# A change to a kernel

A Trainium2 kernel in raw Bass. Each change is traced through the code before it is run; then its result is given, and at the end why.

## The inputs

From the reference program:

~~~python
D_MODEL = 1024
BATCH = 1
SEQ = 256
DEPTH = 2
MIX_WIDTH = D_MODEL
ATT_WIDTH = MIX_WIDTH // 2
FOURIER_WIDTH = MIX_WIDTH - ATT_WIDTH
N_HEADS = 8
HEAD_DIM = ATT_WIDTH // (2 * N_HEADS)
V_HEAD_DIM = 2 * HEAD_DIM
N_FGROUPS = 4
FGROUP_DIM = FOURIER_WIDTH // N_FGROUPS
IN_COLS = 3 * ATT_WIDTH + FOURIER_WIDTH
D_FF = ((8 * D_MODEL + 3 * 256 - 1) // (3 * 256)) * 256
Q_BLOCK = 128
LN_EPS = 1e-5
SUBLN_EPS = 1e-5
ALPHA = (2.0 * DEPTH) ** 0.25
BETA = (8.0 * DEPTH) ** -0.25
LAMBDA_STD = 0.1
DEPTH_2 = 1
N_ATTN_HEADS = 8
HEAD_DIM_2 = 64
ATTN_WIDTH = N_ATTN_HEADS * HEAD_DIM_2
N_CONV_GROUPS = 8
CONV_GROUP_DIM = 64
CONV_WIDTH = N_CONV_GROUPS * CONV_GROUP_DIM
CONV_KSIZE = 3
D_FF_2 = 2816
N_SUBLAYERS = 3
N_MOD = 3
EPS = 1e-6
FFN_RES_WEIGHT = 0.5
MIX_IN_WIDTH = 3 * CONV_WIDTH + 3 * ATTN_WIDTH + 2 * D_MODEL
_drawn_inputs = setup_inputs
def setup_inputs(seed=0):
    out = dict(first_inputs(seed))
    for name, value in second_inputs(seed + 1).items():
        if name != "x":
            out[name + "_2"] = value
    return out
def setup_inputs(seed=0):
    import zlib
    import numpy as np
    out = dict(_drawn_inputs(seed))
    spreads = {}
    factors = {'ln_in_g': 4.515,
     'ln_in_b': 3.253,
     'lam_params': 4.548,
     'subln_g': 8.0,
     'b_f': 8.0,
     'ln1_g': 3.511,
     'ln1_b': 3.409,
     'ln2_g': 3.604,
     'ln2_b': 3.498,
     'norm1_g_2': 8.0,
     'norm2_g_2': 7.262,
     'b_merge_2': 8.0,
     'norm3_g_2': 64.0,
     'final_g_2': 7.961,
     'w_attn_out_2': 3.144}
    for name, (base, spread) in spreads.items():
        noise = np.random.default_rng([zlib.crc32(name.encode()), seed]).standard_normal(out[name].shape)
        drawn = base * np.exp(spread * noise) if base else spread * noise
        out[name] = __import__('jax').numpy.asarray(drawn.astype(out[name].dtype))
    for name, factor in factors.items():
        out[name] = (out[name] * factor).astype(out[name].dtype)
    return out
~~~

## The kernel

This version passes the check below. Parts that the changes do not touch are left out, as marked.

~~~python
import math
from contextlib import ExitStack
import numpy as np
import concourse.bass as bass
from concourse import mybir
F32 = mybir.dt.float32
F32R = mybir.dt.float32r
ALU = mybir.AluOpType
ACT = mybir.ActivationFunctionType
AX_X = mybir.AxisListType.X
P = 128
S = 256
D = 1024
KT = D // P
DEPTH = 2
HEADS = 8
ATT = 512
HD = 32
VD = 64
GROUPS = 4
FF = 2816
FT = FF // (2 * P)
# ... lines 23 to 30 left out
MODS = 3 * KT
SHIFT_SCALE = 2 * KT
HALF = 512
# ... lines 34 to 39 left out
LNI_G, LNI_B, C_COL, B_ADA, NORM_G, B_MERGE, CONV_W = 0, 8, 16, 24, 96, 120, 136
COMMON_COLS = CONV_W + 12
IDENT, TRI, ONES, MASK, DFT_S, DFT_C, DIST, Q_SCALE = 0, 128, 256, 384, 768, 1024, 1280, 1792
# ... lines 43 to 48 left out
def fused_blocks(nc, x, stream, ada, w_f, layer_params, common_params, rows, consts32, out):
    with ExitStack() as ctx:
        def sb(name, shape, dt=F32):
            return ctx.enter_context(nc.sbuf_tensor(name, shape, dt))
        def sem(name):
            return ctx.enter_context(nc.semaphore(name))
# ... lines 55 to 61 left out
        x_full = sb("x_full", [P, 4, S])
# ... lines 63 to 72 left out
        cp = sb("cp", [P, COMMON_COLS])
        c_act = sb("c_act", [P, KT])
        mods = sb("mods", [P, 72])
# ... lines 76 to 81 left out
        work = sb("work", [P, WORK])
# ... lines 83 to 88 left out
        gate_act = view(2 * S)
        hidden = view(2 * S)
# ... lines 91 to 108 left out
        lam_prod = view(2 * HD)
        v_at = used[0]
        v_s = view(2 * ATT).rearrange("p (m n) -> p m n", m=2)
        used[0] = v_at
# ... lines 113 to 118 stand in the diff
        gate_b = view(4 * S).rearrange("p (k n) -> p k n", k=4)
        gate_c = view(4 * S).rearrange("p (k n) -> p k n", k=4)
# ... lines 121 to 132 left out
        ident = c32[:, IDENT:IDENT + P]
        tri = c32[:, TRI:TRI + P]
        ones = c32[:, ONES:ONES + P]
# ... lines 136 to 156 left out
        B = [banks[:, i, :] for i in range(8)]
        GATE, UP = banks[:, 0:2, :], banks[:, 2:4, :]
# ... lines 159 to 166 stand in the diff
        chunk_done = sem("chunk_done")
        consts_landed = sem("consts_landed")
# ... lines 169 to 177 left out
        gate_rows_landed = sem("gate_rows_landed")
        final_row_landed = sem("final_row_landed")
# ... lines 180 to 185 stand in the diff
        gates_kept = sem("gates_kept")
        gate_sums_kept = sem("gate_sums_kept")
# ... lines 188 to 192 left out
        summed = sem("summed")
# ... lines 194 to 214 left out
        first_full_ready = sem("first_full_ready")
# ... lines 216 to 220 left out
        gate_ready = sem("gate_ready")
        up_rest_kept = sem("up_rest_kept")
        up_ready = sem("up_ready")
        silu_done = sem("silu_done")
# ... lines 225 to 287 left out
        def back(n):
            return n if n < 2 * DEPTH else n - 1
        def half_of(n, m):
            return 2 * n + m if n not in (4, 5) else 4 + n + 2 * m
# ... lines 292 to 299 stand in the diff
        FFN1_T = DEPTH * LAYER_CHUNKS // SLOTS
        assert LAYER_CHUNKS % SLOTS == 0 and (3 * FT) % SLOTS == 0
# ... lines 302 to 304 left out
        def _(sp):
            for b in range(4):
                sp.dma_start(h[:, b // 2, b % 2 * HALF:(b % 2 + 1) * HALF],
                             x[b // 2 * P:(b // 2 + 1) * P, b % 2 * HALF:(b % 2 + 1) * HALF]).then_inc(x_landed[b], 16)
# ... lines 309 to 323 left out
            for b in range(4):
                sp.wait_ge(out_ready, b + 1)
                sp.dma_start(out[b // 2 * P:(b // 2 + 1) * P, b % 2 * HALF:(b % 2 + 1) * HALF],
                             z[:, b // 2, b % 2 * HALF:(b % 2 + 1) * HALF]).then_inc(stored, 16)
            sp.wait_ge(stored, 64)
        @block.gpsimd
        def _(pool):
# ... lines 331 to 392 left out
            pool.wait_ge(h_ready, 4 * (2 * DEPTH) + 4)
# ... lines 394 to 399 left out
        def _(pe):
# ... lines 401 to 427 left out
            def high_row(n, k):
                if k == 0:
                    pe.wait_ge(first_hi_ready, back(n) + 1)
                elif k < CASTS:
                    pe.wait_ge(x_hi_ready, (CASTS - 1) * back(n) + k)
                else:
                    pe.wait_ge(last_hi_ready, (KT - CASTS) * back(n) + k - CASTS + 1)
            def low_row(n, k):
                pe.wait_ge(x_ready, 8 * back(n) + k + 1)
            def split_projection(t, j, pair):
                pe.wait_ge(lo_ready, 3 * t + (j + 1))
                wh, wl = chunk(w_hi, j % SLOTS, KT), chunk(w_lo, j % SLOTS, KT)
                for k in range(KT):
                    for n in range(2):
                        cols = slice(n * P, (n + 1) * P)
                        nc.tensor.matmul(pair[:, n, :], wh[:, k, cols], x_parts[:, k, :, :].rearrange("p a n -> p (a n)"),
                                         start=k == 0, stop=False, skip_group_check=True)
                        last = nc.tensor.matmul(pair[:, n, 0:S], wl[:, k, cols], x_hi[:, k, :], start=False,
# ... lines 446 to 453 stand in the diff
                    high_row(n_in, k)
                    for part in (wh, wl):
                        for n in range(2):
                            nc.tensor.matmul(pair[:, n, 0:S], part[:, k, n * P:(n + 1) * P], x_hi[:, k, :],
                                             start=k == 0 and part is wh, stop=False, skip_group_check=True)
                    low_row(n_in, k)
                    for n in range(2):
                        last = nc.tensor.matmul(pair[:, n, S:2 * S], wh[:, k, n * P:(n + 1) * P], x_lo[:, k, :],
                                                start=False, stop=k == KT - 1, skip_group_check=True)
                last.then_inc(chunk_done, 1)
            def second_projection(t, j, pair):
                wh, wl = chunk(w_hi, j % SLOTS, KT), chunk(w_lo, j % SLOTS, KT)
                pe.wait_ge(hi_ready, 3 * t + (j + 1))
                for k in range(KT):
                    for n in range(2):
                        nc.tensor.matmul(pair[:, n, :], wh[:, k, n * P:(n + 1) * P],
                                         x_parts[:, k, :, :].rearrange("p a n -> p (a n)"), start=k == 0, stop=False,
                                         skip_group_check=True)
# ... lines 472 to 524 left out
            def last_to_residual(n, t, j, sources, before=lambda k: None, between=lambda: None, spare=None):
# ... lines 526 to 537 left out
                pe.wait_ge(left_added, HALVED.index(n) + 1)
                to_residual(t, j, sources[0], False, banks=(3,), part=right, done=chunk_done)
                to_residual(t, j + 1, sources[1], False, banks=(3,), stop=True, part=right, done=chunk_done)
            def transposes(n):
                for b in range(4) if n in FIRST_Z else (0, 2, 1, 3):
# ... lines 543 to 549 left out
                    for k in range(4 * c, 4 * c + 4):
                        if m == 1 and k in (0, 2, 4):
                            pe.wait_ge(z_ready, made + k // 2 + 1)
                        last = nc.tensor.transpose(XT[k // 2][:, k % 2 * S + m * P:k % 2 * S + (m + 1) * P],
                                                   z[:, m, k * P:(k + 1) * P], ident)
# ... lines 555 to 561 stand in the diff
                pe.wait_ge(hid_ready, step + 1)
                to_residual(t, j, (hid_hi, hid_lo, (0, 1)), first, done=chunk_done)
            def last_downs(n, t, j, step):
                def between():
                    pe.wait_ge(hid_ready, step + 2)
                    if n in HALVED:
                        pe.wait_ge(gate_ready, step + 2)
                pe.wait_ge(hid_ready, step + 1)
                last_to_residual(n, t, j, ((hid_hi, hid_lo, (0, 1)), (hid_hi2, hid_lo2, (0, 1))), between=between,
                                 spare=B[0] if n in HALVED else None)
            def ffn(t, j, f, n_in, with_ada):
                def gate_up(t, j, i):
                    pe.wait_ge(gate_ready, FT * f + i)
                    split_projection(t, j, GATE)
# ... lines 576 to 591 stand in the diff
            def sum_gates(f, pair, free=lambda c: None):
                for c in range(2):
                    free(c)
                    at = SHIFT_SCALE * P + c * HALF
                    nc.tensor.matmul(pair[c][:, :], ones, ada_acc[:, at:at + HALF], start=True, stop=True)\
# ... lines 597 to 607 stand in the diff
                    nc.tensor.matmul(B[0][:, 0:P], ones_r[:, :], ones_r[:, :], start=True, stop=True,
                                     skip_group_check=True)
            warm_up(30)
            pe.wait_ge(ident_landed, 16)
            for l in range(DEPTH):
# ... lines 613 to 634 left out
                def values(h):
                    pe.wait_ge(aT_ready, 8 * l + (h + 1))
                    bank = B[2 + h // 4]
                    for m in range(2):
                        at = m * S + h % 4 * VD
                        for kk in range(2):
                            last = nc.tensor.matmul(bank[:, at:at + VD], aT_s[:, h % 2, kk, m * P:(m + 1) * P],
                                                    v_s[:, kk, h * VD:(h + 1) * VD], start=kk == 0, stop=kk == 1,
                                                    skip_group_check=True)
                    last.then_inc(o_done, 1)
                def fourier_tables(l, pair):
                    pe.wait_ge(consts_landed, 16)
                    pe.wait_ge(wf_landed, 16 * DEPTH)
# ... lines 648 to 655 left out
                def fourier_features(f):
                    pe.wait_ge(folded_ready, 4 * l + 2 * f + 2)
                    for g in (2 * f, 2 * f + 1):
                        for c in range(2):
                            at = (2 * (g % 2) + c) * P
                            last = nc.tensor.matmul(B[f][:, at:at + P], folded[:, c, g, :],
                                                    tables[:, c, g * P:(g + 1) * P], start=True, stop=True,
                                                    skip_group_check=True)
# ... lines 664 to 675 left out
                def transpose_o(f):
                    pe.wait_ge(on_ready, 2 * l + (f + 1))
                    for e in range(2):
                        for m in range(2):
                            last = nc.tensor.transpose(B[2 + f][:, e * S + m * P:e * S + (m + 1) * P],
                                                       on_s[:, f, m, e * P:(e + 1) * P], ident)
# ... lines 682 to 686 left out
                        pe.wait_ge(mix_a_ready, 2 * l + (k // 2 + 1))
                def mixed_row(i, tile, banks=range(4)):
# ... lines 689 to 707 stand in the diff
                transpose_a(0)
                projection(t, Q1, B[0], x_hi, x_lo, ks=range(6, 8))
# ... lines 710 to 756 left out
                if l > 0:
                    sum_gates(l - 1, B[0:2])
# ... lines 759 to 761 left out
                if l > 0:
                    pe.wait_ge(gate_sums_kept, 2 * l)
# ... lines 764 to 774 stand in the diff
            def z_scores(p):
                if p >= 1:
# ... lines 777 to 785 left out
            def remainders(h):
# ... lines 787 to 792 left out
                for i, part in enumerate((soft_hi[h % 2], soft_lo[h % 2])):
                    nc.tensor.matmul(bank[:, 0:384], tri_r[:, :], part, start=i == 0, stop=False,
                                     skip_group_check=True)
                    last = nc.tensor.matmul(bank[:, P:S], ones_r[:, :], part[:, S:S + P], start=False, stop=i == 1,
                                            skip_group_check=True)
                last.then_inc(rem_done, 1)
            def values2(p):
# ... lines 800 to 802 left out
                for i, (cols, moving) in enumerate(((slice(0, S), slice(0, S)), (slice(P, S), slice(S, S + P)))):
                    for u in range(2):
# ... lines 805 to 807 left out
                        last = nc.tensor.matmul(bank[u * VD:(u + 1) * VD, cols], v_mix[:, i, h * VD:(h + 1) * VD],
                                                log_a[:, h % 4, moving], start=i == 0, stop=i == 1,
# ... lines 810 to 818 stand in the diff
                    pe.wait_ge(proj_evac, EV + j - 3)
                elif 6 <= j < 12:
# ... lines 821 to 867 left out
        def _(act):
            def split(t, j, first=False):
                act.wait_ge(raw_landed[j % SLOTS], landed(t, j))
                if not first:
                    act.wait_ge(chunk_done, 3 * t + (j - 2))
                nc.scalar.activation(w_hi[j % SLOTS][:, :], raw[j % SLOTS][:, :], ACT.Copy).then_inc(hi_ready, 1)
            def split_half(t, j, half):
                cols = slice(half * (CH // 2), (half + 1) * (CH // 2))
                if half == 0:
                    act.wait_ge(raw_landed[j % SLOTS], landed(t, j))
                    act.wait_ge(chunk_done, 3 * t + (j - 2))
                last = nc.scalar.activation(w_hi[j % SLOTS][:, cols], raw[j % SLOTS][:, cols], ACT.Copy)
                if half == 1:
                    last.then_inc(hi_ready, 1)
            def input_full(n, gain, shift, ks=range(KT)):
                for k in ks:
                    act.wait_ge(transposed, 4 * back(n) + k // 2 + 1)
# ... lines 885 to 889 left out
                    if k >= 4:
                        act.wait_ge(x_ready, 8 * back(n) + k - 3)
                    nc.scalar.activation(x_full[:, k % 4, :], source, ACT.Identity, bias=shift(k), scale=gain(k))\
                        .then_inc(x_full_ready, 1)
                    if k >= CASTS:
                        act.wait_ge(x_full_ready, 7 * back(n) + k)
                        nc.scalar.activation(x_hi[:, k, :], x_full[:, k % 4, :], ACT.Copy).then_inc(last_hi_ready, 1)
            def first_scaled(n):
# ... lines 898 to 901 left out
                for b in range(2):
                    cols = slice(b * HALF, (b + 1) * HALF)
                    if n < 4:
                        if n > 0:
                            act.wait_ge(summed, 4 * (n - 1) + b + 1)
# ... lines 907 to 912 left out
            def sums_of_squares(n, banks=range(4)):
                for b in banks:
                    cols = slice(b % 2 * HALF, (b % 2 + 1) * HALF)
                    if b == 3 and n in HALVED:
                        act.wait_ge(left_summed, HALVED.index(n) + 1)
# ... lines 918 to 922 left out
                    else:
                        act.wait_ge(summed, 4 * (n - 2) + b + 1)
                    nc.scalar.activation(z[:, b // 2, cols], h[:, b // 2, cols], ACT.Square, scale=D ** -0.5,
                                         accum_out=squares[:, b:b + 1]).then_inc(squares_done, 1)
            def ffn(t, j, f, final=False):
# ... lines 928 to 931 left out
                def silu(n):
                    act.wait_ge(gate_ready, n + 1)
                    act.wait_ge(hidden_ready, n)
                    nc.scalar.activation(gate_act, gate_rest, ACT.Silu).then_inc(silu_done, 1)
# ... lines 936 to 955 left out
                act.wait_ge(gate_ready, FT * f + 1)
                nc.scalar.activation(gate_act, gate_rest, ACT.Silu).then_inc(silu_done, 1)
# ... lines 958 to 970 left out
                with act.Fori(0, FT - 3) as i:
                    step(t + i, j + 5, FT * f + i + 2)
                t = t + (FT - 3)
                gate_rest_out(t, j + 5)
                split(t, j + 8)
                silu(FT * f + (FT - 1))
                up_rest_out(t, j + 5, FT * f + (FT - 1))
# ... lines 978 to 983 stand in the diff
                for c in range(2):
                    act.wait_ge(gates_reduced, 2 * f + c + 1)
                    nc.scalar.activation(gate_sums[:, c * HALF:(c + 1) * HALF], pair[c][:, :], ACT.Copy)\
                        .then_inc(gate_sums_kept, 1)
            def layer_columns(l, gain, shift):
                return lambda k: lp[l][:, gain + k:gain + k + 1], lambda k: lp[l][:, shift + k:shift + k + 1]
            def modulation_columns(i):
                return lambda k: gains[:, i, k:k + 1], lambda k: mods[:, MODS * i + k:MODS * i + k + 1]
            act.dma_start(c32[:, 0:TRI], consts32[:, 0:TRI]).then_inc(ident_landed, 16)
            act.dma_start(cp[:, :], common_params).then_inc(common_landed, 16)
            act.wait_ge(common_landed, 16)
            nc.scalar.activation(c_act[:, :], cp[:, C_COL:C_COL + KT], ACT.Silu).then_inc(c_act_ready, 1)
            first_scaled(0)
            act.wait_ge(first_half_landed, 16)
            nc.scalar.activation(w_hi[0][:, 0:CH // 4], raw[0][:, 0:CH // 4], ACT.Copy).then_inc(first_half_hi, 1)
            for l in range(DEPTH):
                t = LT * l
                def keep_tokens(j, out):
                    act.wait_ge(chunk_done, 3 * t + (j + 1))
                    for m in range(2):
                        nc.scalar.activation(out[:, m, :], B[m][:, :], ACT.Copy).then_inc(proj_evac, 1)
                def keep_fourier(j):
                    f = j - U0
                    act.wait_ge(chunk_done, 3 * t + (j + 1))
                    nc.scalar.activation(u_s[:, 2 * f:2 * f + 2, :], B[1][:, :].rearrange("p (g n) -> p g n", g=2),
                                         ACT.Copy).then_inc(proj_evac, 1)
# ... lines 1010 to 1022 left out
                def keep_tables(l, pair):
                    for c in range(2):
                        act.wait_ge(tables_done, 2 * l + c + 1)
                        nc.scalar.activation(tables[:, c, :], pair[c][:, :], ACT.Copy).then_inc(tables_kept, 1)
# ... lines 1027 to 1041 left out
                def keep_spectrum(f):
                    act.wait_ge(spectrum_done, 2 * l + f + 1)
                    nc.scalar.activation(spectrum[:, f, :], B[f][:, :], ACT.Copy).then_inc(spectrum_kept, 1)
# ... lines 1045 to 1050 left out
                def mix_fourier(g):
                    act.wait_ge(y_full_ready, 4 * l + (g + 1))
                    nc.scalar.activation(mix_hi[:, 4 + g, :], y_full[:, g % 2, :], ACT.Copy).then_inc(mix_f_hi, 1)
# ... lines 1054 to 1068 left out
                if l == 0:
                    input_full(0, *columns, range(0, 2))
                    nc.scalar.activation(w_hi[0][:, CH // 4:CH // 2], raw[0][:, CH // 4:CH // 2], ACT.Copy)\
                        .then_inc(first_half_hi, 1)
                    act.wait_ge(raw_landed[0], 16)
                    nc.scalar.activation(w_hi[0][:, CH // 2:], raw[0][:, CH // 2:], ACT.Copy).then_inc(hi_ready, 1)
                input_full(2 * l, *columns, range(2 if l == 0 else 0, KT // 2))
                if l == 0:
# ... lines 1077 to 1082 stand in the diff
                nc.scalar.activation(lam_exp, lam_sum, ACT.Exp).then_inc(lam_exp_ready, 1)
                keep_tokens(V1, v_s)
# ... lines 1085 to 1134 left out
                if l > 0:
                    keep_gate_sums(l - 1, B[0:2])
# ... lines 1137 to 1140 left out
                ffn(t, G0, l)
            split(FFN1_T, 1)
# ... lines 1143 to 1159 stand in the diff
                bank = (B[2 + j % 2] if j < 4 else B[j % 2])[:, :].rearrange("p (m n) -> p m n", m=2)
                if j < 2:
                    if j == 1:
                        for m in range(2):
                            nc.scalar.activation(v_mix[:, m, :], B[m][:, :], ACT.Copy).then_inc(proj_evac, 1)
# ... lines 1165 to 1170 left out
                nc.scalar.activation(out, bank, ACT.Copy, scale=scale).then_inc(proj_evac, 1)
# ... lines 1172 to 1182 left out
            def soft_round(h):
# ... lines 1184 to 1186 left out
                nc.scalar.activation(soft_hi[h % 2], soft[h % 3], ACT.Copy).then_inc(soft_hi_ready, 1)
# ... lines 1188 to 1190 left out
            def heads_hi(p):
                act.wait_ge(o2_done, 2 * p + 2)
                nc.scalar.activation(mix_hi[:, p, :], B[6 + p % 2][:, 0:S], ACT.Copy).then_inc(o2_hi, 1)
            def conv_round(n):
                act.wait_ge(conv_step, 4 * n + 4)
                nc.scalar.activation(mix_hi[:, 4 + n, :], conv_y[:, n, :], ACT.Copy).then_inc(conv_hi, 1)
# ... lines 1197 to 1254 left out
        def _(dve):
            def split(t, j):
                dve.wait_ge(hi_ready, 3 * t + (j + 1))
                nc.vector.tensor_tensor(w_lo[j % SLOTS][:, :], raw[j % SLOTS][:, :],
                                        w_hi[j % SLOTS][:, :].bitcast(F32), ALU.subtract).then_inc(lo_ready, 1)
# ... lines 1260 to 1285 left out
            def layer_residual(n, chunks, banks=range(4)):
                dve.wait_ge(h_ready, 4 * n)
                for b in banks:
                    bank_summed(n, b, chunks)
                    nc.vector.scalar_tensor_tensor(tile_of(h, b), tile_of(h, b), ALPHA, RES[b][:, :], ALU.mult,
                                                   ALU.add).then_inc(summed, 1)
                    dve.wait_ge(summed, 4 * (n - 1) + b + 1)
# ... lines 1293 to 1299 left out
            def layer_scaled(n):
                dve.wait_ge(inv_root_ready, 2 * n + 2)
                for b, start, stop in LAST_Z:
                    nc.vector.tensor_scalar(piece_of(z, b, start, stop), piece_of(h, b, start, stop), moments[:, 1, 0:1],
                                            inv_root[:, 1:2], ALU.subtract, ALU.mult).then_inc(z_ready, 1)
            LEFT, RIGHT = slice(HALF, HALF + S), slice(HALF + S, D)
            def gated_residual(n, chunks):
# ... lines 1307 to 1310 left out
                def gated_left(source, step, done):
                    nc.vector.scalar_tensor_tensor(z[:, 1, LEFT], source, factor, gate_rows[:, i, LEFT], ALU.mult,
                                                   ALU.mult).then_inc(left_gated, 1)
                    dve.wait_ge(left_gated, 2 * at + step)
                    nc.vector.tensor_tensor(h[:, 1, LEFT], h[:, 1, LEFT], z[:, 1, LEFT], ALU.add).then_inc(done, 1)
# ... lines 1316 to 1318 left out
                for b in range(4):
# ... lines 1320 to 1328 left out
                    nc.vector.scalar_tensor_tensor(z[:, b // 2, cols], RES[b][:, HALF - (cols.stop - cols.start):HALF],
                                                   factor, gate_rows[:, i, cols], ALU.mult, ALU.mult).then_inc(gated, 1)
                    dve.wait_ge(gated, 4 * i + b + 1)
                    nc.vector.tensor_tensor(h[:, b // 2, cols], h[:, b // 2, cols], z[:, b // 2, cols], ALU.add)\
                        .then_inc(summed, 1)
                    if b == 2:
                        sum_of_squares(n, 0)
            def sum_of_squares(n, m):
# ... lines 1337 to 1348 left out
                nc.vector.tensor_scalar(spread[:, m:m + 1], squares[:, 2 * m:2 * m + 1], squares[:, 2 * m + 1:2 * m + 2],
                                        RMS_EPS, ALU.add, ALU.add).then_inc(spread_ready, 1)
            def rms_scaled(n, m, banks=range(4)):
                dve.wait_ge(inv_root_ready, half_of(n, m) + 1)
                for b, start, stop in LAST_Z if m == 1 else ((0, 0, HALF), (1, 0, HALF)):
                    if b not in banks:
                        continue
                    nc.vector.tensor_scalar(piece_of(z, b, start, stop), piece_of(h, b, start, stop),
                                            inv_root[:, m:m + 1], None, ALU.mult).then_inc(z_ready, 1)
            def rms_norm(n, t, j):
                if n == 5:
                    split_part(t, j, 0, 1)
                else:
# ... lines 1362 to 1374 stand in the diff
                nc.vector.tensor_tensor(x_lo[:, 0, :], x_full[:, 0, :], x_hi[:, 0, :].bitcast(F32), ALU.subtract)\
                    .then_inc(x_ready, 1)
            def input_split(n, ks):
                for k in ks:
                    dve.wait_ge(x_full_ready, 7 * back(n) + k)
                    if k < CASTS:
                        nc.vector.tensor_copy(x_hi[:, k, :], x_full[:, k % 4, :]).then_inc(x_hi_ready, 1)
                        dve.wait_ge(x_hi_ready, (CASTS - 1) * back(n) + k)
                    else:
                        dve.wait_ge(last_hi_ready, (KT - CASTS) * back(n) + k - CASTS + 1)
                    nc.vector.tensor_tensor(x_lo[:, k, :], x_full[:, k % 4, :], x_hi[:, k, :].bitcast(F32),
                                            ALU.subtract).then_inc(x_ready, 1)
            def modulation_column(i):
# ... lines 1388 to 1397 stand in the diff
                    .then_inc(mods_step, 1)
            def keep_gates(f):
                dve.wait_ge(gate_rows_landed, 48)
                for c in range(2):
                    dve.wait_ge(gate_sums_kept, 2 * f + c + 1)
                    row = gate_rows[:, f, c * HALF:(c + 1) * HALF]
                    nc.vector.tensor_tensor(row, gate_sums[:, c * HALF:(c + 1) * HALF], row, ALU.add)\
                        .then_inc(gates_kept, 1)
            def ffn(t, j, f, with_ada, final=False):
                def gate_summed(n):
                    dve.wait_ge(gate_rest_kept, n + 1)
                    rest = gate_rest.rearrange("p (a n) -> p a n", a=2)
                    nc.vector.tensor_tensor(rest, GATE[:, :, 0:S], rest, ALU.add).then_inc(gate_ready, 1)
                def after_up(n, first=False):
                    dve.wait_ge(up_rest_kept, n + 1)
                    rest = up_sum.rearrange("p (a n) -> p a n", a=2)
                    nc.vector.tensor_tensor(rest, UP[:, :, 0:S], rest, ALU.add).then_inc(up_ready, 1)
# ... lines 1415 to 1418 left out
                    nc.vector.tensor_tensor(hidden, gate_act, up_sum, ALU.mult).then_inc(hidden_ready, 1)
# ... lines 1420 to 1425 left out
                def ada_tile(i):
# ... lines 1427 to 1429 left out
                    nc.vector.tensor_scalar(acc, ada_raw[:, 0, :], c_act[:, 0:1], None, ALU.mult).then_inc(ada_step, 1)
                    for k in range(1, KT):
                        dve.wait_ge(ada_step, KT * a + k)
                        nc.vector.scalar_tensor_tensor(acc, ada_raw[:, k, :], c_act[:, k:k + 1], acc, ALU.mult,
                                                       ALU.add).then_inc(ada_step, 1)
                def step(t, j, n, i):
# ... lines 1436 to 1442 left out
                    if with_ada:
# ... lines 1444 to 1449 stand in the diff
                gate_summed(FT * f + 1)
                split(t, j + 5)
                after_up(FT * f + 1)
                split(t, j + 6)
                dve.wait_ge(chunk_done, 3 * t + (j + 5))
                hidden_lo(FT * f + 1)
# ... lines 1456 to 1474 left out
            for l in range(DEPTH):
                t = LT * l
                layer_scaled(2 * l)
                if l == 0:
                    dve.wait_ge(common_landed, 16)
                    first_row(0, cp[:, LNI_G:LNI_G + 1], cp[:, LNI_B:LNI_B + 1])
# ... lines 1481 to 1486 left out
                                            w_hi[0][:, CH // 2:].bitcast(F32), ALU.subtract).then_inc(lo_ready, 1)
# ... lines 1488 to 1494 stand in the diff
                    input_split(2 * l, range(KT // 2, KT))
# ... lines 1496 to 1499 left out
                dve.wait_ge(params_landed, 16 * DEPTH)
                lam_rows = lp[l][:, LAM_ROWS:LAM_ROWS + 4 * HD]
                nc.vector.tensor_tensor(lam_prod, lam_rows[:, 0:2 * HD], lam_rows[:, 2 * HD:4 * HD], ALU.mult)\
# ... lines 1503 to 1520 left out
                def combine(h):
# ... lines 1522 to 1527 left out
                    for m in range(2):
                        nc.vector.scalar_tensor_tensor(probs[:, h % 3, 0, m, :], probs[:, h % 3, 1, m, :],
                                                       ratios[:, m:m + 1], probs[:, h % 3, 0, m, :], ALU.mult,
                                                       ALU.add).then_inc(a_ready, 1)
# ... lines 1532 to 1538 left out
                def bias_columns():
                    dve.wait_ge(first_done, l + 1)
                    nc.vector.scalar_tensor_tensor(y_bias, B[2][:, 0:GROUPS], S ** -0.5, lp[l][:, B_F:B_F + GROUPS],
                                                   ALU.mult, ALU.add).then_inc(y_bias_ready, 1)
# ... lines 1543 to 1578 left out
                def mix_attention(f):
                    dve.wait_ge(mix_a_hi, 2 * l + (f + 1))
                    nc.vector.scalar_tensor_tensor(mix_lo[:, 2 * f:2 * f + 2, :],
                                                   B[2 + f][:, :].rearrange("p (e n) -> p e n", e=2), subg,
                                                   mix_hi[:, 2 * f:2 * f + 2, :].bitcast(F32), ALU.mult,
                                                   ALU.subtract).then_inc(mix_a_ready, 1)
                dve.wait_ge(lam_exp_ready, l + 1)
# ... lines 1586 to 1591 stand in the diff
                add_bias(1)
                combine(0)
# ... lines 1594 to 1639 left out
            def last_rows(m):
                for b in (2 * m, 2 * m + 1):
                    nc.vector.scalar_tensor_tensor(tile_of(z, b), tile_of(h, b), moments[:, m, 0:1],
                                                   gain_rows[:, 0, b % 2 * HALF:(b % 2 + 1) * HALF], ALU.subtract,
                                                   ALU.mult).then_inc(y_ready, 1)
                dve.wait_ge(inv_root_ready, half_of(4, m) + 1)
                for b in (2 * m, 2 * m + 1):
                    dve.wait_ge(y_ready, b + 1)
                    nc.vector.scalar_tensor_tensor(tile_of(h, b), tile_of(z, b), inv_root[:, m:m + 1],
                                                   gain_rows[:, 1, b % 2 * HALF:(b % 2 + 1) * HALF], ALU.mult,
                                                   ALU.add).then_inc(h_ready, 1)
# ... lines 1651 to 1668 left out
            split(MIX_T, 1)
            input_split(6, range(KT // 2, KT))
            t = MIX_T
            split(t, 2)
            split(t, 3)
            dve.wait_ge(consts_landed, 16)
            nc.vector.memset(vpad[:, :, 0:2], 0.0).then_inc(pads_ready, 1)
# ... lines 1676 to 1681 stand in the diff
                    dve.wait_ge(o2_done, h - 3)
                nc.vector.tensor_tensor(log_a[:, h % 4, :], B[2 + h % 2][:, 0:384], cap, ALU.min).then_inc(capped, 1)
            def softplus(h):
# ... lines 1685 to 1687 left out
                nc.vector.scalar_tensor_tensor(soft[h % 3], log_a[:, h % 4, :], 0.0, remain[:, h % 2, :], ALU.max,
                                               ALU.add).then_inc(soft_raw, 1)
# ... lines 1690 to 1705 left out
            def conv(i):
                dve.wait_ge(chunk_done, 3 * t + 11 + i)
                dve.wait_ge(proj_evac, 8 * DEPTH + 10)
                nc.vector.tensor_tensor(vpad[:, 2 * i:2 * i + 2, 2:S + 2],
                                        B[i][:, :].rearrange("p (m n) -> p m n", m=2), gate_c[:, 2 * i:2 * i + 2, :],
                                        ALU.mult).then_inc(cx_evac, 1)
                dve.wait_ge(cx_evac, i + 1)
                dve.wait_ge(pads_ready, 1)
                for n in (2 * i, 2 * i + 1):
                    y = conv_y[:, n, :]
                    tap = [cp[:, CONV_W + 4 * w + n:CONV_W + 4 * w + n + 1] for w in range(3)]
                    nc.vector.tensor_scalar(y, vpad[:, n, 0:S], tap[0], None, ALU.mult).then_inc(conv_step, 1)
# ... lines 1718 to 1722 left out
                    nc.vector.tensor_tensor(y, y, gate_b[:, n, :], ALU.mult).then_inc(conv_step, 1)
# ... lines 1724 to 1749 left out
            for j, banks in ((20, B[2:4]), (21, B[4:6])):
                dve.wait_ge(chunk_done, 3 * t + j + 1)
                dve.wait_ge(proj_evac, 8 * DEPTH + 18)
                for q in range(2):
                    p = 2 * (j - 20) + q
                    nc.vector.tensor_tensor(branch[:, 2 * p:2 * p + 2, :],
                                            banks[q][:, :].rearrange("p (m n) -> p m n", m=2),
                                            sig_a[:, 2 * p:2 * p + 2, :], ALU.mult).then_inc(branch_a, 1)
                split(t, j + 3)
            for j, banks in ((22, B[6:8]), (23, B[0:2])):
                dve.wait_ge(chunk_done, 3 * t + j + 1)
                for q in range(2):
                    p = 2 * (j - 22) + q
                    nc.vector.tensor_tensor(sig_b[:, 2 * p:2 * p + 2, :],
                                            banks[q][:, :].rearrange("p (m n) -> p m n", m=2),
                                            sig_b[:, 2 * p:2 * p + 2, :], ALU.mult).then_inc(branch_b, 1)
                for q in range(2):
# ... lines 1767 to 1769 left out
                    nc.vector.tensor_tensor(branch[:, 2 * p:2 * p + 2, :], branch[:, 2 * p:2 * p + 2, :],
                                            sig_b[:, 2 * p:2 * p + 2, :], ALU.add).then_inc(merged_done, 1)
# ... lines 1772 to 1790 left out
            def out_tile(b):
                m = b // 2
                dve.wait_ge(inv_root_ready, 2 * 8 + m + 1)
                nc.vector.scalar_tensor_tensor(tile_of(z, b), tile_of(h, b), inv_root[:, m:m + 1],
                                               gain_rows[:, 0, b % 2 * HALF:(b % 2 + 1) * HALF], ALU.mult,
                                               ALU.mult).then_inc(out_ready, 1)
# ... lines 1797 to 1893 left out
~~~

## The check

Each version is built for the chip and then run in the instruction-level simulator with its race detector on. The run must end, and the outputs must be finite and agree with the reference within bounds. A version can fail by a data race, a semaphore race, a deadlock, NaN or inf, wrong values, a read of memory that it has not written, or a refusal by the build. The simulator fills memory that was never written with NaN and refuses most reads of bytes that still belong to an earlier tile. The race detector takes semaphore waits and drains, with what follows from them, as order. Queue order serves between TensorE's matmuls and transposes, except in the row-tile case below; on another engine it does not order a compute instruction's write after an earlier compute instruction's read, whatever the distance. It also counts as data races, when nothing orders them, two engines on one PSUM bank and 32-partition quadrant, reads included; two matmuls from different row tiles of one tiling mode into one bank and quadrant; and two Pool instructions in which different Q7 cores both read or both write the same 16 partitions, the cores being counted from each operand's start partition. A wait on an engine's compute instruction covers its earlier compute instructions. Most reads of SBUF or PSUM bytes last written under another tensor's name are refused, padding included.

## Change 1, to the kernel above

~~~diff
--- before.py
+++ after.py
@@ -113,6 +113,7 @@
         folded = view(2 * GROUPS * P).rearrange("p (c g n) -> p c g n", c=2, g=GROUPS)
         cosines = view(GROUPS * COS).rearrange("p (g n) -> p g n", g=GROUPS)
         aT_s = work[:, 0:4 * S].rearrange("p (b k n) -> p b k n", b=2, k=2)
+        shift_rows = gate_act
         ada_acc = work[:, ffn_end:ffn_end + ADA_STEPS * ADA_COLS]
         ada_raw = work[:, attn_end:attn_end + KT * ADA_COLS].rearrange("p (k n) -> p k n", k=KT)
         used[0] = attn_end
@@ -159,8 +160,7 @@
         RES = B[4:8]
         SCORES = B[4:8]
         XT = B[2:6]
-        def copy_bank(n):
-            return B[0] if n == 5 else B[6]
+        COPY, SHIFTS = B[6], B[7]
         raw_landed = [sem(f"raw_landed{i}") for i in range(SLOTS)]
         hi_ready = sem("hi_ready")
         lo_ready = sem("lo_ready")
@@ -180,6 +180,8 @@
         ada_landed = sem("ada_landed")
         ada_step = sem("ada_step")
         shifts_reduced = sem("shifts_reduced")
+        shift_rows_kept = sem("shift_rows_kept")
+        shifts_turned = sem("shifts_turned")
         gates_reduced = sem("gates_reduced")
         ones_ready = sem("ones_ready")
         ada_kept = sem("ada_kept")
@@ -292,8 +294,10 @@
         FIRST_Z = {0: 0, 1: 1, 2: 2, 3: 3, 5: 4}
         Z_MADE = {0: 0, 1: 3, 2: 6, 3: 9, 4: 12, 5: 12, 6: 15, 7: 20}
         LAST_Z = ((2, 0, S), (2, S, HALF), (3, 0, HALF))
-        HALVED = (7, 8)
+        HALVED = (6, 7, 8)
         CASTS = KT - 2
+        QUARTERS = P // HD
+        assert SHIFT_SCALE == QUARTERS * (HALF // P)
         def landed(t, j):
             return 16 * (t + (j // SLOTS + 1))
         MIX_T = (DEPTH * LAYER_CHUNKS + 3 * FT) // SLOTS
@@ -446,8 +450,6 @@
                                                 stop=k == KT - 1, skip_group_check=True)
                 last.then_inc(chunk_done, 1)
             def entry_projection(t, j, pair, n_in):
-                if n_in == 5:
-                    pe.wait_ge(first_full_ready, back(5) + 1)
                 pe.wait_ge(lo_ready, 3 * t + (j + 1))
                 wh, wl = chunk(w_hi, j % SLOTS, KT), chunk(w_lo, j % SLOTS, KT)
                 for k in range(KT):
@@ -555,7 +557,7 @@
                         if m == 1 and k % 2 == 1:
                             last.then_inc(transposed, 1)
                         if k == 1:
-                            last = nc.tensor.transpose(copy_bank(n)[:, m * P:(m + 1) * P], z[:, m, 0:P], ident)
+                            last = nc.tensor.transpose(COPY[:, m * P:(m + 1) * P], z[:, m, 0:P], ident)
                             if m == 1:
                                 last.then_inc(first_copied, 1)
             def ffn_down(t, j, step, first=False):
@@ -576,16 +578,18 @@
                     pe.wait_ge(up_ready, FT * f + i)
                     split_projection(t, j + 1, UP)
                 entry_projection(t, j, GATE, n_in)
+                if n_in == 5:
+                    turn_shifts(1)
                 second_projection(t, j + 1, UP)
                 gate_up(t, j + 2, 1)
+                if n_in == 5:
+                    pe.wait_ge(ada_kept, 2)
                 ffn_down(t, j + 4, FT * f, first=True)
                 with pe.Fori(0, FT - 3) as i:
                     gate_up(t + i, j + 5, i + 2)
                     ffn_down(t + i, j + 7, FT * f + i + 1)
                 gate_up(t + (FT - 3), j + 5, FT - 1)
                 last_downs((2, 4, 6, 8)[f], t + (FT - 3), j + 7, FT * f + (FT - 2))
-                if with_ada:
-                    sum_shifts(f)
             def left_read(n, c):
                 if c == 1:
                     pe.wait_ge(left_summed, HALVED.index(n) + 1)
@@ -597,11 +601,16 @@
                         .then_inc(gates_reduced, 1)
             def sum_shifts(f):
                 pe.wait_ge(ada_step, KT * ADA_STEPS * (f + 1))
-                pe.wait_ge(gate_ready, FT * f + FT)
-                for q in range(SHIFT_SCALE):
-                    last = nc.tensor.matmul(B[1][:, q:q + 1], ada_acc[:, q * P:(q + 1) * P], ones[:, 0:1],
-                                            start=True, stop=True, skip_group_check=True)
-                last.then_inc(shifts_reduced, 1)
+                pe.wait_ge(summed, 4 * (2, 4, 5)[f])
+                for g in range(QUARTERS):
+                    nc.tensor.matmul(SHIFTS[g * HD:(g + 1) * HD, :], ones[:, 0:HD],
+                                     ada_acc[:, g * HALF:(g + 1) * HALF], start=True, stop=True,
+                                     skip_group_check=True).then_inc(shifts_reduced, 1)
+            def turn_shifts(f):
+                pe.wait_ge(shift_rows_kept, f + 1)
+                for c in range(HALF // P):
+                    last = nc.tensor.transpose(SHIFTS[:, c * P:(c + 1) * P], shift_rows[:, c * P:(c + 1) * P], ident)
+                last.then_inc(shifts_turned, 1)
             def warm_up(count):
                 pe.wait_ge(ones_ready, 1)
                 for _ in range(count):
@@ -689,19 +698,23 @@
                     to_residual(t, O0 + i, (mix_hi, mix_lo, (tile - tile % 2, tile - tile % 2 + 1)), i == 0,
                                 mixed_tile, rows=(tile % 2,), banks=banks,
                                 done=chunk_done if tile % 2 == 1 else None)
+                if l > 0:
+                    sum_shifts(l - 1)
                 transposes(2 * l)
-                if l > 0:
-                    pe.wait_ge(ada_kept, l)
                 for c in range(2):
                     token_projection(t, V0 + c, B[0:2], c, 2 * l)
                 if l == 0:
                     fourier_tables(0, B[6:8])
+                else:
+                    turn_shifts(l - 1)
                 projection(t, Q0, B[2], x_hi, x_lo)
                 projection(t, K0, B[3], x_hi, x_lo)
                 pe.wait_ge(proj_evac, 8 * l + 2)
                 projection(t, Q1, B[0], x_hi, x_lo, ks=range(0, 2))
                 pe.wait_ge(proj_evac, 8 * l + 4)
                 pe.wait_ge(tables_kept, 2 * l + 2)
+                if l > 0:
+                    pe.wait_ge(ada_kept, l)
                 scores(0)
                 projection(t, Q1, B[0], x_hi, x_lo, ks=range(2, 6))
                 scores(1)
@@ -764,11 +777,12 @@
                 else:
                     pe.wait_ge(tables_kept, 4)
                 ffn(t, G0, l, 2 * l + 1, True)
-            sum_gates(1, B[6:8], lambda c: pe.wait_ge(summed, 4 * 3 + c + 3))
+            sum_gates(1, B[0:2], lambda c: pe.wait_ge(gate_ready, FT * DEPTH))
+            sum_shifts(1)
             transposes(5)
             pe.wait_ge(gate_sums_kept, 4)
-            pe.wait_ge(ada_kept, 2)
             ffn(FFN1_T, 0, 2, 5, True)
+            sum_shifts(2)
             transposes(6)
             t = MIX_T
             EV = 8 * DEPTH
@@ -810,9 +824,9 @@
                                                 skip_group_check=True)
                         if i == 1:
                             last.then_inc(o2_done, 1)
-            pe.wait_ge(ada_kept, 3)
             for c in range(2):
                 token_projection(t, c, B[0:2], c, 6)
+            turn_shifts(2)
             for j in range(2, 20):
                 bank = B[2 + j % 2] if j < 4 else B[j % 2]
                 if 4 <= j < 6:
@@ -978,6 +992,9 @@
                 if not final:
                     split(t, j + 9)
                 hidden_hi(FT * f + (FT - 1), hid_hi2)
+            def keep_shift_rows(f):
+                act.wait_ge(shifts_reduced, QUARTERS * (f + 1))
+                nc.scalar.activation(shift_rows, SHIFTS, ACT.Copy).then_inc(shift_rows_kept, 1)
             def keep_gate_sums(f, pair):
                 if f > 0:
                     act.wait_ge(gates_kept, 2 * f)
@@ -1077,6 +1094,8 @@
                     split(t, 1, first=True)
                 input_full(2 * l, *columns, range(KT // 2, KT))
                 split(t, 2, first=l == 0)
+                if l > 0:
+                    keep_shift_rows(l - 1)
                 act.wait_ge(params_landed, 16 * DEPTH)
                 split(t, 3)
                 act.wait_ge(lam_step, 2 * l + 2)
@@ -1143,17 +1162,20 @@
             sums_of_squares(5, (0, 1))
             first_scaled(5)
             sums_of_squares(5, (2, 3))
-            keep_gate_sums(1, B[6:8])
+            keep_gate_sums(1, B[0:2])
             act.wait_ge(mods_step, 1)
             input_full(5, *modulation_columns(0))
+            keep_shift_rows(1)
             split(FFN1_T, 2)
             ffn(FFN1_T, 0, 2)
             sums_of_squares(6, range(3))
-            split(MIX_T, 1)
+            split_half(MIX_T, 1, 0)
             sums_of_squares(6, (3,))
+            split_half(MIX_T, 1, 1)
             act.wait_ge(mods_step, 2)
             input_full(6, *modulation_columns(1))
             t = MIX_T
+            keep_shift_rows(2)
             split(t, 2)
             for j in range(6):
                 act.wait_ge(chunk_done, 3 * t + j + 1)
@@ -1362,13 +1384,11 @@
                     rms_scaled(n, 0, (1,) if n in HALVED else (0, 1))
                 sum_of_squares(n, 1)
                 rms_scaled(n, 1)
-                if n < 7:
-                    keep_shifts(n - 4)
             def first_row(n, gain, shift):
                 dve.wait_ge(first_copied, back(n) + 1)
                 if n > 0:
                     dve.wait_ge(x_ready, 8 * back(n))
-                nc.vector.tensor_scalar(x_full[:, 0, :], copy_bank(n)[:, 0:S], gain, shift, ALU.mult, ALU.add)\
+                nc.vector.tensor_scalar(x_full[:, 0, :], COPY[:, 0:S], gain, shift, ALU.mult, ALU.add)\
                     .then_inc(first_full_ready, 1)
                 dve.wait_ge(first_full_ready, back(n) + 1)
                 dve.wait_ge(first_hi_ready, back(n) + 1)
@@ -1388,10 +1408,11 @@
                 dve.wait_ge(mods_step, i + 1)
                 return gains[:, i, 0:1], mods[:, MODS * i:MODS * i + 1]
             def keep_shifts(f):
-                dve.wait_ge(shifts_reduced, f + 1)
-                nc.vector.tensor_tensor(mods[:, MODS * f:MODS * f + SHIFT_SCALE], B[1][:, 0:SHIFT_SCALE],
-                                        cp[:, B_ADA + MODS * f:B_ADA + MODS * f + SHIFT_SCALE], ALU.add)\
-                    .then_inc(ada_kept, 1)
+                dve.wait_ge(shifts_turned, f + 1)
+                nc.vector.tensor_tensor(mods[:, MODS * f:MODS * f + SHIFT_SCALE].rearrange("p (g c) -> p g c", g=QUARTERS),
+                                        SHIFTS.rearrange("p (c g r) -> p g c r", g=QUARTERS, r=HD)[:, :, :, 0],
+                                        cp[:, B_ADA + MODS * f:B_ADA + MODS * f + SHIFT_SCALE]
+                                        .rearrange("p (g c) -> p g c", g=QUARTERS), ALU.add).then_inc(ada_kept, 1)
                 dve.wait_ge(ada_kept, f + 1)
                 nc.vector.scalar_tensor_tensor(gains[:, f, :], mods[:, MODS * f + KT:MODS * f + 2 * KT], 1.0,
                                                cp[:, NORM_G + KT * f:NORM_G + KT * f + KT], ALU.add, ALU.mult)\
@@ -1444,6 +1465,8 @@
                         ada_tile(i)
                 gate_summed(FT * f)
                 split(t, j + 3)
+                if f == 2:
+                    keep_shifts(1)
                 after_up(FT * f, first=True)
                 split(t, j + 4)
                 hidden_lo(FT * f)
@@ -1488,7 +1511,6 @@
                     input_split(0, range(KT // 2, KT))
                     split(t, 1)
                 else:
-                    keep_shifts(l - 1)
                     first_row(2 * l, lp[l - 1][:, LN2_G:LN2_G + 1], lp[l - 1][:, LN2_B:LN2_B + 1])
                     input_split(2 * l, range(1, KT // 2))
                     split(t, 1)
@@ -1586,6 +1608,8 @@
                 nc.vector.tensor_scalar(neg_lam, lam_exp[:, 1:2], lam_exp[:, 0:1], lp[l][:, LAM_INIT:LAM_INIT + 1],
                                         ALU.subtract, ALU.subtract).then_inc(neg_lam_ready, 1)
                 split(t, 4)
+                if l > 0:
+                    keep_shifts(l - 1)
                 split(t, 5)
                 dve.wait_ge(neg_lam_ready, l + 1)
                 add_bias(0)
@@ -1676,6 +1700,8 @@
             nc.vector.tensor_copy(tri_r[:, :], tri).then_inc(tri_ready, 1)
             for j in range(1, 6):
                 split(t, j + 3)
+                if j == 2:
+                    keep_shifts(2)
             def cap_scores(h):
                 dve.wait_ge(z_done, h + 1)
                 if h >= 4:
~~~

### Trace

1. Hunks in order.
- `shift_rows = gate_act`: a new name for 512 columns of `work`.
- `copy_bank` is replaced by `COPY, SHIFTS = B[6], B[7]`.
- New semaphores `shift_rows_kept` and `shifts_turned`.
- `HALVED` gains 6; `QUARTERS` = 128/32 = 4.
- `entry_projection` loses its n_in == 5 wait; `transposes` copies to B[6].
- PE `ffn`: `turn_shifts(1)` between entry and second projection, an `ada_kept` 2 wait, and `sum_shifts` removed from the end.
- `sum_shifts` becomes four 32-row matmuls into B[7]; `turn_shifts` makes four transposes into B[7].
- Layer 1, `sum_gates(1, ...)` and the mix are re-ordered on PE.
- ACT gains `keep_shift_rows`, and the split at `MIX_T` is halved.
- DVE `keep_shifts` reads B[7] and moves to later places.

2. Is the layout right? `SHIFTS[g * HD:(g + 1) * HD, :]` receives the sums of `ada_acc[:, g*512:(g+1)*512]`, repeated on 32 rows. Transpose c puts row g*32+r, columns c*128+p, at partition p, column c*128+g*32+r. The read `"p (c g r) -> p g c r"` at r = 0 gives (g, c), the shift for tile 4g+c. `mods` is split as (g c), so for g=3, c=3 it is column 15. The assert holds: 16 = 4 * 4. The values match the old q order.

3. Operand legality. The stationary operand is [128, 32], the moving one [128, 512], and an output row is 2048 bytes, exactly one bank. Output starts 0, 32, 64 and 96 are the column tiles the Trainium skill's TensorE page lists. These are column tiles, not row tiles, so each quadrant of B[7] has one writer. The DVE add has one PSUM input; the ACT copy is fp32 PSUM to SBUF. Each `start=True` clears only its own quadrant, and all 128 rows are written before ACT reads.

4. Does B[7] collide with RES[3]? `pe.wait_ge(summed, 4 * (2, 4, 5)[f])` gives 8, 16, 20. Layer residuals n=2 and n=4 end at 4*(n-1)+4 = 8 and 16; the gated residual n=6 ends at 4*(6-2)+4 = 20. In layer 1, `scores(0)` writes B[4:8] only after `ada_kept` 1. In FFN 2, `ffn_down` writes RES after `ada_kept` 2. PE's transposes wait for ACT's copy through `shift_rows_kept`. The bank holds.

5. `sum_gates(1, B[0:2])` now comes before `sum_shifts(1)` and has no `ada_step` wait of its own. Its free wait is `gate_ready` 22, on DVE, and PE has also passed `hid_ready` 22 in `last_downs`. The printed ada tiles lie in `step`, before that last DVE gate sum; the tail between is partly left out. No fault is shown. ACT's read of B[0:2] ends before `gate_sums_kept` 4, which PE awaits before FFN 2 writes GATE.

6. Is the removed `first_full_ready` wait still needed? It guarded B[0] while that was the copy bank. The copy is now in B[6], whose next writer in FFN 2 is the down projection, after hidden values that depend on the first row. Closed.

7. `HALVED` = (6, 7, 8): the printed uses go by `HALVED.index(n)`, so they shift together. Spare B[0] for n=6 is released by `gate_ready` step+2. Its next writer is `token_projection(t, 0, ...)`, whose rows need x from z of m=1, made after the left half is summed.

8. Is there a cycle in FFN 2? PE runs entry projection, then `turn_shifts(1)` needing `shift_rows_kept` 2. ACT issues that after `input_full(5)`, needing `shifts_reduced` 8, which PE gave before `transposes(5)`. DVE `keep_shifts(1)` needs `shifts_turned` 2, then releases `up_ready` for PE's next up chunk. No cycle appears. In the mix, the first two chunks precede `turn_shifts(2)`, and DVE reaches `keep_shifts(2)` after split 5, which needs chunk 2, issued after the turn. That runs too.

9. Who next writes the bytes of `shift_rows`? They are `gate_act`, and ACT writes that in every FFN. In FFN 2 (f=2, FT=11) PE's queue is: entry projection of chunk 0 with `chunk_done` 3t+1; `turn_shifts(1)`, four transposes reading `shift_rows`; second projection of chunk 1 with `chunk_done` 3t+2. ACT's opening is `act.wait_ge(gate_ready, FT * f + 1)`, then `nc.scalar.activation(gate_act, gate_rest, ACT.Silu)`. That value, 23, is raised by DVE's `gate_summed(22)`, which waits `gate_rest_kept` 23, the ACT evacuation of gate chunk 0. Such an evacuation needs only `chunk_done` 3t+1.

10. Does some other edge carry the end of `turn_shifts(1)` to that Silu? Its signal is `shifts_turned` 2. The only reader is DVE `keep_shifts(1)`, which stands after `gate_summed(FT * f)` and `split(t, j + 3)`, so gate_ready 23 precedes it. The `ada_kept` 2 wait is on PE. ACT's splits wait `3 * t + (j - 2)`: `split(t, 3)` needs 3t+1, only the entry chunk. A `split(t, 4)` or the first up evacuation would need 3t+2 and so cover the turn. The opening lines before the Silu are partly left out; the printed tail has `gate_rest_out`, `split(t, j + 8)`, `silu`, then `up_rest_out`, so the order there is gate, split by three, Silu. On that order nothing separates PE's read from ACT's write. A semaphore on the entry matmul says nothing of later transposes.

11. The other two turns. In layer 1, `turn_shifts(0)` precedes Q0, and the next FFN's Silu is far later. `aT_s` is written after scores, themselves behind `ada_kept` 1. Whether `v_s`, written by ACT after chunk V1, overlaps `gate_act` is decided in left-out lines. `v_mix` in the mix is likewise undecidable.

12. Weighing. Layout, banks, cycles and counts hold. The weak place is `gate_act` reused under another name in FFN 2: the transposes' read of `shift_rows` against the first Silu's write, with gate_ready 23 reachable from the entry chunk alone. It would appear as a data race even where timing makes values right. The doubt is ACT's left-out opening; a smaller doubt is the builder's treatment of output start 96. The forecast is a data race.

Verdict before the run: it fails with a data race (chance of passing: 35 in 100).

### Result

The version failed with a data race.

~~~text
RaceCondition: Single-core race (core 0)
WRITE(work) without proper synchronization with prior op READ(work) which is PE instruction #3269, but this WRITE is only synchronized with PE instructions through #3268.
Prior Instruction I-2731 :  PE Matmult wait:S[shift_rows_kept]>=2 out=[dt.float32@bank_set+3584:[[4096, 128], [1, 128]]] in=[dt.float32@c32_set:[[1796, 128], [1, 128]], dt.float32@work_set:[[10888, 128], [1, 128]]] start_tensor_calc=True stop_tensor_calc=True is_transpose=True tile_size=(128, 128) tile_position=(0, 0) 
Current Instruction I-5731 : ACT Activation wait:S[gate_ready]>=23 out=[dt.float32@work_set:[[10888, 128], [1, 512]]] in=[dt.float32@work_set+7168:[[10888, 128], [1, 512]], 0, 1, 0] func=ActivationFunctionType.Silu  update:S[silu_done]++1
~~~

## Trying a fix

Steps 9 and 10 found this: PE #3269 is the first transpose of `turn_shifts(1)`, waiting `shift_rows_kept` 2; ACT's I-5731 is the opening Silu, whose `gate_ready` 23 covers PE only through #3268. ACT must await `shifts_turned` 2 before overwriting `gate_act`.

~~~diff
--- before.py
+++ after.py
@@ -968,4 +968,6 @@
                 gate_rest_out(t, j)
                 split(t, j + 3)
+                if f == 2:
+                    act.wait_ge(shifts_turned, 2)
                 act.wait_ge(gate_ready, FT * f + 1)
                 nc.scalar.activation(gate_act, gate_rest, ACT.Silu).then_inc(silu_done, 1)
~~~

`shifts_turned` 2 rises on the last of the four transposes, so all reads precede the Silu. No cycle appears: the turn needs only `shift_rows_kept` 2, issued earlier on ACT, and stands before the second projection. The third increment follows the counted ones on PE. The mix's third turn may still hide a fault: its next writer of these bytes is not printed, though `v_mix` likely lies elsewhere. Chance of passing: 80 in 100.

The patched version passed the check.

The run confirms that the added wait removes the race and brings no deadlock; the patched version was not run on a chip. It cures the fault: the order it adds is that the opening Silu follows the four transposes, and the work itself is unchanged. "ACT must await `shifts_turned` 2" is too strong: `chunk_done` 3t+2, raised behind the turn on PE, would also cover them. "`v_mix` likely lies elsewhere" guessed at left-out lines. No other place to mend shows.

## Why change 1 failed

The rule is in the check text: semaphore waits make order, and a wait on a compute instruction covers the earlier compute instructions of the signalling engine, nothing later. Before the change PE did not read `gate_act` for the shifts; its printed reader was DVE's product, which `silu` awaits through `hidden_ready`.

The Trainium skill, in "Trainium Architecture — The Big Picture", calls unsynced access by independent engines a real hazard, so a chip could turn overwritten rows into wrong shifts. The failing version was not run on a chip.

The trace in hindsight. The forecast was right. Step 10 decided it: `gate_summed(FT * f)` precedes `keep_shifts(1)`, so 23 can be reached without the turn. Step 9 found the shared bytes and the counts 23 and 3t+1, which recount correctly.

Step 7 is false in "the printed uses go by `HALVED.index(n)`": several test only `n in HALVED`, such as `spare=B[0] if n in HALVED else None`.

Steps 5 and 10 leaned on left-out lines. The message settles the ACT opening, since the Silu is synchronized only through #3268. The patched version settles that the build takes output start 96, and that the bank and semaphore order satisfies the check. It still borrows `gate_act`, so step 11's other two turns pass as well: whether or not `v_s` or `v_mix` shares those bytes, the check finds no unordered access there.

To carry over. When a new name borrows a scratch view, find the next writer of those bytes on every engine and check that it is ordered after every read of the borrowed view, by its own wait, through other waits or by an explicit drain, and not merely after an earlier instruction on the reader's queue. The write into the borrowed view needs the same check against the earlier users of the bytes.
